# A change to a kernel

A Trainium2 kernel in Tile. Each change is traced through the code before it is run; then its result is given, and at the end why.

## The inputs

From the reference program:

~~~python
D_MODEL = 1024
BATCH = 1
SEQ = 256
DEPTH = 2
SSM_WIDTH = 512
SSM_GROUP = 16
SSM_GROUPS = SSM_WIDTH // SSM_GROUP
SSM_STATE = 64
LOG_DT_MIN = math.log(1e-3)
LOG_DT_MAX = math.log(1e-1)
ATTN_HEADS = 8
HEAD_DIM = 64
ATTN_WIDTH = ATTN_HEADS * HEAD_DIM
Q_BLOCK = 128
D_FF = 2816
FFN_RES = 0.5
N_SUB = 3
RMS_EPS = 1e-6
IN_WIDTH = SSM_WIDTH + 3 * ATTN_WIDTH + ATTN_HEADS + 2 * D_MODEL
kernel_name = "hybrid_s5_fox_macaron_adaln"
_drawn_inputs = setup_inputs
def setup_inputs(seed: int = 0) -> dict:
    key = jax.random.key(seed)
    ks = jax.random.split(key, 24)
    f32 = jnp.float32
    nrm = lambda k, shape, s: jax.random.normal(k, shape, f32) * s
    D, G, P, N = D_MODEL, SSM_GROUPS, SSM_STATE, SSM_GROUP
    a_im_init = jnp.pi * jnp.arange(P, dtype=f32)
    return {
        "x": nrm(ks[0], (BATCH, SEQ, D), 1.0),
        "c": nrm(ks[1], (BATCH, D), 1.0),
        "mod_w": nrm(ks[2], (DEPTH, D, N_SUB * 3 * D), 0.5 * D ** -0.5),
        "mod_b": nrm(ks[3], (DEPTH, N_SUB * 3 * D), 0.01),
        "norm_pre": 1.0 + nrm(ks[4], (DEPTH, N_SUB, D), 0.02),
        "norm_post": 1.0 + nrm(ks[5], (DEPTH, N_SUB, D), 0.02),
        "ffn_w_in": nrm(ks[6], (DEPTH, 2, D, 2 * D_FF), D ** -0.5),
        "ffn_w_out": nrm(ks[7], (DEPTH, 2, D_FF, D), D_FF ** -0.5),
        "mix_w_in": nrm(ks[8], (DEPTH, D, IN_WIDTH), D ** -0.5),
        "forget_b": 3.0 + nrm(ks[9], (DEPTH, ATTN_HEADS), 0.5),
        "ssm_a_re": -0.5 + nrm(ks[10], (DEPTH, G, P), 0.01),
        "ssm_a_im": a_im_init + nrm(ks[11], (DEPTH, G, P), 0.01),
        "ssm_log_dt": jax.random.uniform(ks[12], (DEPTH, G), f32, LOG_DT_MIN, LOG_DT_MAX),
        "ssm_b_re": nrm(ks[13], (DEPTH, G, P, N), (2 * N) ** -0.5),
        "ssm_b_im": nrm(ks[14], (DEPTH, G, P, N), (2 * N) ** -0.5),
        "ssm_c_re": nrm(ks[15], (DEPTH, G, N, P), (2 * P) ** -0.5),
        "ssm_c_im": nrm(ks[16], (DEPTH, G, N, P), (2 * P) ** -0.5),
        "ssm_d": nrm(ks[17], (DEPTH, SSM_WIDTH), 1.0),
        "glu_w": nrm(ks[18], (DEPTH, SSM_WIDTH, 2 * D), SSM_WIDTH ** -0.5),
        "attn_w_out": nrm(ks[19], (DEPTH, ATTN_WIDTH, D), ATTN_WIDTH ** -0.5),
        "mix_w_out": nrm(ks[20], (DEPTH, D, D), D ** -0.5),
    }
def setup_inputs(seed=0):
    import zlib
    import numpy as np
    out = dict(_drawn_inputs(seed))
    spreads = {}
    factors = {'mod_b': 2.841,
     'norm_pre': 4.477,
     'norm_post': 5.63,
     'ssm_a_re': 64.0,
     'ssm_a_im': 27.776,
     'ssm_log_dt': 30.368,
     'ssm_b_re': 38.92,
     'ssm_b_im': 39.496,
     'ssm_c_re': 37.52,
     'ssm_c_im': 38.72}
    for name, (base, spread) in spreads.items():
        noise = np.random.default_rng([zlib.crc32(name.encode()), seed]).standard_normal(out[name].shape)
        drawn = base * np.exp(spread * noise) if base else spread * noise
        out[name] = __import__('jax').numpy.asarray(drawn.astype(out[name].dtype))
    for name, factor in factors.items():
        out[name] = (out[name] * factor).astype(out[name].dtype)
    return out
~~~

## The kernel

This version passes the check below. Parts that the changes do not touch are left out, as marked.

~~~python
import inspect
import numpy as np
import concourse.bacc as bacc
import concourse.bass as bass
import concourse.tile as tile
from concourse import bass_utils, mybir
F32 = mybir.dt.float32
F32R = mybir.dt.float32r
I32 = mybir.dt.int32
AF = mybir.ActivationFunctionType
ALU = mybir.AluOpType
AX = mybir.AxisListType
P = 128
D = 1024
SEQ = 256
NL = 2
FF = 2816
NU = FF // 256
TAIL = 4
H = 8
DH = 64
EPS = 1e-6
ROOT = 32.0
NEG = -1e30
MAGIC = 12582912.0
RAW = 11
SLOTS = 42
AHEAD = 6
HELD = 4
DEEP = 10
SPREAD = ((0, -4), (14, -10), (4, -12))
HOLD = 0.6
KEPT = {"ffn": 10, "mix0": 7, "mix1": 23, "mix2": 22, "mix3": 14, "mix4": 11}
TABLES = (11, 8)
TICKS = (1, 2)
FIRST = 1
TURN = 0.8
SLACK = 0.3
HASTE = 0.9
NEAR = 1
LATER = 4
SCAN, GELU, MERGE, TR = 0.5, 0.95, 0.5, 1.5
ENG = {mybir.EngineType.PE, mybir.EngineType.DVE, mybir.EngineType.Activation, mybir.EngineType.SP, mybir.EngineType.Pool}
CHUNK = {"u": 0, "q": 512, "k": 1024, "v": 1536, "ga0": 2056, "ga1": 2568, "gb0": 3080, "gb1": 3592}
def sub_weights(l, s, first=False):
    if s != 1:
        f = s // 2
        fi = lambda i: [("fi", l, f, i, j) for j in range(4)]
        fo = lambda i: [("fo", l, f, 2 * i), ("fo", l, f, 2 * i + 1)]
        if first:
            out = []
            for i in range(4, NU):
                out += fo(i - 4) + fi(i)
        else:
            out = fi(0) + fi(1)
            for i in range(2, NU):
                out += fi(i)
                if i - 2 < NU - TAIL:
                    out += fo(i - 2)
        for i in range(NU - TAIL, NU):
            out += fo(i)
        return out
    out = []
    for c in ("v", "ga0", "q", "k", "u", "ga1", "gb0", "gb1"):
        out += [("mi", l, c, j) for j in range(4)]
    out += [("ao", l, k) for k in range(4)]
    for n in range(2):
        out += [("gl", l, n, k) for k in range(4)]
    out += [("mo", l, k) for k in range(8)]
    return out
def vec(l, s, r):
    return [("mod", l, s, r, b) for b in range(8)]
def stream_order():
    order = []
    first = [("mod", 0, 0, r, k) for k in range(8) for r in (1, 0)]
    order += first[0:2] + [("fi", 0, 0, 0, 0)] + first[2:4]
    for n in range(1, 16):
        order += [("fi", 0, 0, n % 4, n // 4)] + first[3 + n:4 + n]
    mods = [
        vec(0, 0, 2) + vec(0, 1, 1) + vec(0, 1, 0),
        vec(0, 2, 1) + vec(0, 2, 0) + vec(0, 1, 2),
        vec(1, 0, 1) + vec(1, 0, 0) + vec(0, 2, 2) + vec(1, 1, 1),
        vec(1, 1, 0) + vec(1, 0, 2) + vec(1, 1, 2),
        [],
        vec(1, 2, 2),
    ]
    mods[2] += vec(1, 2, 1) + vec(1, 2, 0)
    for g in range(6):
        l, s = divmod(g, 3)
        w = sub_weights(l, s, g == 0)
        m = mods[g]
        lo, hi = SPREAD[0 if g == 0 else 1 + s % 2]
        hi += len(w)
        at = [lo + (hi - lo) * i // len(m) for i in range(len(m))]
        n = 0
        for i, key in enumerate(w):
            while n < len(m) and at[n] <= i:
                order.append(m[n])
                n += 1
            order.append(key)
        assert n == len(m)
    return order
class Timed:
    def __init__(self, plan, name, eng):
        self.plan, self.name, self.eng = plan, name, eng
    def __getattr__(self, op):
        f = getattr(self.eng, op)
        def call(*a, **k):
            r = f(*a, **k)
            outs = [k.get("out", a[0] if a else None), k.get("accum_out")]
            aps = [x for x in (*a, *k.values()) if isinstance(x, bass.AP)]
            self.plan.issue(self.name, op, [x for x in outs if isinstance(x, bass.AP)], aps, a)
            return r
        return call
class Task:
    def __init__(self, plan, gen, rank):
        self.plan, self.gen, self.rank, self.done = plan, gen, rank, False
        plan.tasks.append(self)
        self.at = 0.0
        plan.run(self)
    def request(self):
        return self.eng, self.at
    def run(self):
        self.eng = None
        try:
            self.eng, *deps = next(self.gen)
            if self.eng == "wait":
                self.on = deps[0]
            else:
                self.at = self.plan.ready(deps)
        except StopIteration:
            self.done, self.eng = True, None
            self.at = max(self.plan.clk[e] for e in ("dve", "act")) + self.plan.LATENCY
            self.plan.tasks.remove(self)
class Plan:
    LATENCY = 0.2
    DRAIN = 0.12
    SETS = {AF.Silu: 0, AF.Exp: 1, AF.Gelu_apprx_tanh: 2}
    def __init__(self):
        self.clk = dict.fromkeys(("pe", "dve", "act", "pool", "dma"), 0.0)
        self.times, self.tasks, self.untimed = {}, [], set()
        self.busy = False
        self.floor, self.set, self.last = None, 0, set()
    def ready(self, deps, eng=None):
        at = lambda t, e: 0.0 if e == eng else t
        return max((d if isinstance(d, float) else at(*self.times.get(d.tensor.name, (0.0, eng))) for d in deps),
                   default=0.0)
    def cost(self, eng, op, outs, aps):
        n = max(x.free_size() for x in (outs or aps))
        if eng == "pe":
            if op == "transpose":
                return 0.107
            r = aps[-1]
            c = r.free_size() / 2400
            return max(c, 0.107) if r.dtype == F32R else max(4 * c, 0.214)
        if eng == "dve":
            return 0.07 + n / 960
        if eng == "act":
            return (0.1 if len(aps) < 3 else 0.18) + n / 1200
        if eng == "pool":
            return 0.4 + n / 400
        return n * 4 * P / 360e3
    def issue(self, eng, op, outs, aps, args=()):
        t = max(self.clk[eng], self.ready([x for x in aps if x.tensor.name not in self.untimed], eng))
        if eng == "dma":
            t = max(t, self.clk["pe"] if self.floor is None else self.floor)
        if eng == "dve":
            if any(x.tensor.name in self.last for x in aps[len(outs):]):
                t += self.DRAIN
            self.last = {x.tensor.name for x in outs}
        t += self.cost(eng, op, outs, aps)
        if eng == "act":
            new = self.SETS.get(args[2], self.set)
            t += 1.28 * (new != self.set)
            self.set = new
        self.clk[eng] = t
        for x in outs:
            self.times[x.tensor.name] = t + (2.0 if eng == "dma" else self.LATENCY), eng
        if eng == "pe":
            self.pace()
    def run(self, task):
        busy, self.busy = self.busy, True
        task.run()
        self.busy = busy
    def pick(self, until):
        now = self.clk["pe"]
        best, soon = None, {}
        for t in sorted(self.tasks, key=lambda t: t.rank):
            eng, at = t.request()
            if eng == "wait" and t.on.done:
                return t
            if eng in (None, "pe", "wait"):
                continue
            at = max(at, self.clk[eng])
            if t.rank <= 0:
                soon[eng] = min(at, soon.get(eng, at))
            elif soon.get(eng, 1e9) < max(at, now) + HOLD:
                continue
            at = max(at, now)
            if at <= until and (best is None or at < best[0]):
                best = at, t
        return best and best[1]
    def pace(self):
        while not self.busy:
            t = self.pick(self.clk["pe"])
            if t is None:
                return
            self.run(t)
    def advance(self, cond):
        while not cond():
            t = self.pick(1e9)
            assert t is not None
            self.run(t)
    def finish(self, task):
        while not task.done:
            if task.eng == "pe":
                self.clk["pe"] = max(self.clk["pe"], task.at)
                self.run(task)
            elif task.eng == "wait":
                self.finish(task.on)
                self.run(task)
            else:
                self.advance(lambda: task.done or task.eng in ("pe", "wait"))
    def tick(self, most=9):
        for t in list(self.tasks):
            eng, at = t.request()
            if eng == "pe" and at <= self.clk["pe"] + 0.2 and most:
                self.run(t)
                most -= 1
class Part:
    def __init__(self, plan, request, run, rank):
        self.request, self.run, self.get_rank = request, run, rank
        plan.tasks.append(self)
    rank = property(lambda self: self.get_rank())
class Later:
    def __init__(self, plan, vector):
        self.plan, self.vector, self.ops = plan, vector, []
    def __getattr__(self, op):
        return lambda *a, **k: self.ops.append((getattr(self.vector, op), a, k))
    def run(self):
        end = 0.0
        while self.ops:
            if self.plan.clk["dve"] >= end:
                yield "dve",
                end = self.plan.clk["dve"] + TURN
            f, a, k = self.ops.pop(0)
            f(*a, **k)
            f = a = k = None
    def mix(self, a, b):
        na, nb = len(a), len(b)
        i = j = 0
        while i < na or j < nb:
            if j == nb or i < na and i * nb <= j * na:
                self.ops.append(a[i])
                i += 1
            else:
                self.ops.append(b[j])
                j += 1
    def take(self):
        ops, self.ops = self.ops, []
        return ops
class Stream:
    def __init__(self, kb, ws, order):
        self.kb, self.ws, self.order, self.plan = kb, ws, order, kb.plan
        self.dma = 0
        self.kept = KEPT["ffn"]
        self.hurry, self.over = None, []
        self.raw, self.mods, self.split = [], [], []
        self.live, self.fresh = {}, set()
        ahead = lambda: 0.4 if len(self.fresh) < NEAR else 1 if len(self.fresh) < AHEAD else 4
        Part(self.plan, self.hi_at, self.hi, ahead)
        Part(self.plan, self.lo_at, self.lo, ahead)
        Part(self.plan, self.mod_at, self.mod, self.mod_rank)
    def pump(self, most=None):
        kb, most = self.kb, most or RAW
        while self.dma < len(self.order) and len(self.raw) + len(self.mods) < most and self.used() < self.room():
            key = self.order[self.dma]
            t = kb.r4(f"raw{self.dma}")
            self.plan.floor = self.over[-DEEP] if len(self.over) >= DEEP else 0.0
            kb.nc.sync.dma_start(t, self.ws[self.dma])
            self.plan.floor = None
            (self.mods if key[0] == "mod" else self.raw).append((key, t))
            self.dma += 1
    def used(self):
        return len(self.raw) + len(self.mods) + 2 * (len(self.live) + len(self.split))
    def room(self):
        return SLOTS - self.kept - (TABLES[self.kb.stage] if self.kb.stage is not None else 0)
    def hi_at(self):
        if not self.raw or self.used() >= self.room() and len(self.fresh) + len(self.split) > 1:
            return None, 0.0
        return "act", self.plan.ready([self.raw[0][1]])
    def hi(self):
        key, t = self.raw.pop(0)
        hi = self.kb.r4("hi", F32R)
        self.kb.nc.scalar.activation(hi, t, AF.Copy)
        self.split.append((key, t, hi))
        self.pump()
    def lo_at(self):
        return ("dve", self.plan.ready([self.split[0][2]])) if self.split else (None, 0.0)
    def lo(self):
        key, t, hi = self.split.pop(0)
        lo = self.kb.r4("lo", F32R)
        self.kb.nc.vector.tensor_tensor(lo, t, hi, op=ALU.subtract)
        self.live[key] = hi, lo
        self.fresh.add(key)
        self.over.append(self.plan.clk["dve"])
    def mod_at(self):
        return ("dve", self.plan.ready([self.mods[0][1]])) if self.mods else (None, 0.0)
    def mod_rank(self):
        if self.mods and self.mods[0][0][1:3] == (0, 0) and self.mods[0][0][4] < FIRST:
            return 0
        return self.hurry if self.hurry is not None else 1 if len(self.mods) >= HELD else 3
    def mod(self):
        self.kb.mod_piece(*self.mods.pop(0))
        self.over.append(self.plan.clk["dve"])
        self.pump()
    def need(self, key):
        if key not in self.live:
            self.plan.advance(lambda: key in self.live)
        self.fresh.discard(key)
        return self.live[key]
    def done(self, key):
        del self.live[key]
        self.pump()
class Engines:
    def __init__(self, plan, nc):
        self.tensor = Timed(plan, "pe", nc.tensor)
        self.vector = Timed(plan, "dve", nc.vector)
        self.scalar = Timed(plan, "act", nc.scalar)
        self.gpsimd = Timed(plan, "pool", nc.gpsimd)
        self.sync = Timed(plan, "dma", nc.sync)
        self.raw = nc
class Kern:
    def __init__(self, tc, I, out, order):
        self.plan = Plan()
        self.tc, self.nc, self.I, self.out = tc, Engines(self.plan, tc.nc), I, out
        self.rows, self.vecs, self.xr, self.stage, self.bt = {}, {0, 1}, {}, None, None
        self.order = order
        self.n = 0
    def r4(self, name, dtype=F32, shape=(P, D)):
        self.n += 1
        return self.r4p.tile(list(shape), dtype, tag="r4", name=f"{name}_{self.n}")
    def sm(self, name, w=16):
        self.n += 1
        return self.smp.tile([P, 16], F32, tag="sm", name=f"{name}_{self.n}")[:, 0:w]
    def psum(self, name):
        self.n += 1
        return self.psp.tile([P, D], F32, tag="ps", name=f"{name}_{self.n}")
    def task(self, gen, rank=0):
        return Task(self.plan, gen, rank)
    def finish(self, task):
        self.plan.finish(task)
    def tick(self, most=9):
        self.plan.tick(most)
    def mm3(self, out, lh, ll, rh, rl, first, last):
        mm = self.nc.tensor.matmul
        mm(out, lh, rh, start=first, stop=False)
        mm(out, lh, rl, start=False, stop=False)
        mm(out, ll, rh, start=False, stop=last)
# ... lines 360 to 377 left out
    def mod_finish(self, l, s, r, bs):
        v = self.nc.vector
        i, n = 9 * l + 3 * s + r, 3 * l + s
        at = lambda t, k: t[:, 8 * k + bs.start:8 * k + bs.stop]
        col = at(self.mc, i)
        v.tensor_tensor(col, col, at(self.mb, i), op=ALU.add)
        if r == 1:
            v.scalar_tensor_tensor(col, col, 1.0, at(self.npre, n), op0=ALU.add, op1=ALU.mult)
        elif r == 2:
            v.scalar_tensor_tensor(col, col, 1.0 if s == 1 else 0.5, at(self.npost, n), op0=ALU.mult, op1=ALU.mult)
    def mod_rows(self, i):
        nc = self.nc
        n = 8 if i == 17 else 24
        yield "pe", self.plan.clk["dve"] + 0.2
        ps = self.psum("gT")
        nc.tensor.transpose(ps[0:n, 0:P], self.mc[:, 8 * i:8 * i + n], self.ident)
        t = self.r4("gT")
        nc.vector.tensor_copy(t[0:n, 0:P], ps[0:n, 0:P])
        nc.sync.dma_start(self.scr[("g", i)], t[0:n, 0:P])
# ... lines 397 to 409 left out
    def sumsq(self, src, junk, name):
        ss = self.sm(name)
        self.nc.scalar.activation(junk, src, AF.Square, accum_out=ss[:, 0:1])
        return ss
    def rstd(self, ss):
        g = self.nc.gpsimd
        g.tensor_scalar(ss[:, 1:2], ss[:, 0:1], D * EPS, None, op0=ALU.add)
        g.tensor_tensor(ss[:, 2:3], ss[:, 1:2], self.mhalf, op=ALU.pow)
        return ss[:, 2:3]
    def chain(self, m, y, rows, xn):
# ... lines 420 to 427 left out
        nc.vector.scalar_tensor_tensor(self.x[m], t, r, self.x[m], op0=ALU.mult, op1=ALU.add)
        if len(rows) == 1:
            nc.sync.dma_start(self.out[m], self.x[m])
            return
# ... lines 432 to 435 left out
    def x_need(self, m, k):
        if (m, k) not in self.xr:
            self.plan.advance(lambda: (m, k) in self.xr)
        return self.xr[m, k]
    def x_parts(self, m, k):
        for i in (0, 1) if m is None else (m,):
            t = self.x_need(i, k)
            self.plan.clk["pe"] = max(self.plan.clk["pe"], t)
        i = slice(0, 2) if m is None else m
        return self.xh[:, i, k, :], self.xl[:, i, k, :]
    def x_done(self, m, k):
        self.xr[m, k] = self.plan.clk["dve"] + self.plan.LATENCY
# ... lines 448 to 459 left out
        def split():
            for k in range(8):
                yield "dve", hi[k]
                sl = slice(k * P, k * P + P)
                nc.vector.scalar_tensor_tensor(self.xl[:, m, k, :], pt[:, sl], self.mc[:, c + k:c + k + 1],
                                               self.xh[:, m, k, :], op0=ALU.add, op1=ALU.subtract)
                self.x_done(m, k)
# ... lines 467 to 499 left out
    def ffn_in(self, units):
        l, f = self.l, self.s // 2
        pss = {i: self.psum(f"f{i}") for i in units}
        for j in range(4):
            for i in units:
# ... lines 505 to 514 left out
                if j == 3:
                    self.ht[i] = self.task(self.ffn_act(i, pss.pop(i)))
                elif len(units) == 1 and i > 5 and j in TICKS and self.settled(i - 1):
                    self.tick(1)
                self.st.done(key)
# ... lines 520 to 532 left out
    def settled(self, i):
        t = self.ht.get(i)
        return not isinstance(t, Task) or t.done
    def unit(self, i):
        if isinstance(self.ht[i], Task):
            self.finish(self.ht[i])
        return self.ht[i]
# ... lines 540 to 560 left out
        def act():
            hm = h[:, 256 * m:256 * m + 256]
            yield "act", ps
            nc.scalar.activation(hm, o[:, 0:256], AF.Silu)
            yield "dve", h
            nc.vector.tensor_tensor(hm, hm, o[:, 256:512], op=ALU.mult)
# ... lines 567 to 577 left out
        def split():
            ht = self.r4("ht", F32R)
            src = ps.rearrange("p (m f t) -> p m f t", m=2, f=4)[:, :, 0:2, :]
            hi, lo = (ht[:, 512 * c:512 * c + 512].rearrange("p (f m t) -> p m f t", f=2, m=2) for c in range(2))
            yield "act", ps
            nc.scalar.activation(hi, src, AF.Copy)
            yield "dve", ht
            nc.vector.tensor_tensor(lo, src, hi, op=ALU.subtract)
            self.ht[i] = ht
        self.ht[i] = self.task(split())
    def out_piece(self, y, lh, ll, w, first, last):
        mm = self.nc.tensor.matmul
        wh, wl = w
        for n in range(2):
            mm(y[:, 512 * n:512 * n + 512], lh, wh[:, 512 * n:512 * n + 512], start=first, stop=False)
        for n in range(2):
            mm(y[:, 512 * n:512 * n + 512], lh, wl[:, 512 * n:512 * n + 512], start=False, stop=False)
        for n in range(2):
            mm(y[:, 512 * n:512 * n + 512], ll, wh[:, 512 * n:512 * n + 512], start=False, stop=last)
    def ffn_out(self, i, ms):
        l, f = self.l, self.s // 2
        ht = self.unit(i)
        for c in range(2):
            key = ("fo", l, f, 2 * i + c)
            w = self.st.need(key)
            if c == 1 and len(ms) == 2:
                self.tick()
            for m in ms:
# ... lines 606 to 612 left out
    def ffn_begin(self, hook):
        self.fps, self.ht = {}, {}
        self.ffn_nat(0, 0)
        self.ffn_nat(1, 0, hook)
    def ffn_outs(self, i):
        if i == 0:
            self.y = [self.psum("y0"), self.psum("y1")]
        self.ffn_out(i, [0, 1])
# ... lines 621 to 651 left out
    def ffn_tail(self, m, hook=None):
        if m == 1 and hook is None:
            self.ffn_end(self.last)
            return
        for i in range(NU - TAIL, NU):
            self.ffn_out(i, [m])
            if hook and i > NU - TAIL:
                hook(i == NU - 1)
# ... lines 660 to 693 left out
    def end_half(self, n, y, t, ss, row):
        nc = self.nc
        w = slice(512 * n, 512 * n + 512)
        yield "act", y
        nc.scalar.activation(t[:, w], y, AF.Square, accum_out=ss[n][:, 0:1])
        yield "dve", y, row
        nc.vector.tensor_tensor(t[:, w], y, row[:, w], op=ALU.mult)
# ... lines 701 to 748 left out
    def mix_vg(self, m, hook=None):
        nc = self.nc
        h = slice(512 * m, 512 * m + 512)
        for c, ps in zip(("v", "ga0"), self.pvg):
            self.proj_nat(ps[:, h], c, m, hook if c == "ga0" else None)
            if c == "v":
                nc.scalar.activation(self.v[:, h], ps[:, h], AF.Copy)
            else:
                nc.scalar.activation(self.sga[0][:, h], ps[:, h], AF.Tanh, scale=0.5)
    def mix_begin(self, hook):
        self.st.kept = KEPT["mix0"]
        self.v = self.r4("v")
        self.pvg = [self.psum(c) for c in ("v", "ga0")]
        self.sga = [self.r4("sga0")]
        self.sgb = []
        self.mix_vg(0, hook)
    def gates(self, c, tiles):
        ps = self.psum(c)
        yield from self.proj_both(ps, c)
        t = self.r4(c)
        self.nc.scalar.activation(t, ps, AF.Tanh, scale=0.5)
        tiles.append(t)
    def fill(self, cond, begun=False):
        while self.fillers and not cond() and (self.begun() or not begun):
            self.fill_one()
    def fill_one(self):
        if next(self.fillers[0], True):
            self.fillers.pop(0)
    def begun(self):
        return self.fillers and inspect.getgeneratorstate(self.fillers[0]) == inspect.GEN_SUSPENDED
    def past(self, task):
        return lambda: task.done and task.at <= self.plan.clk["pe"] + SLACK
    def there(self, *tiles):
        return lambda: self.plan.ready(tiles) <= self.plan.clk["pe"] + SLACK
    def scratch_in(self, name, key):
        t = self.r4(name)
        self.nc.sync.dma_start(t, self.scr[key])
        return t
# ... lines 787 to 805 left out
        def transposes(j):
            if j == 1:
                for m in range(2):
                    nc.tensor.transpose(pf[:, 512 + 8 * m:520 + 8 * m], ft[0:8, P * m:P * m + P], self.ident[0:8, 0:8])
                forget.append(self.task(self.log_sigmoid(pf[:, 512:528], lf)))
# ... lines 811 to 847 left out
        self.at = self.r4("ath", F32R), self.r4("atl", F32R)
# ... lines 849 to 890 left out
        def chunks(dt, u):
            ys.append(self.psum("ys"))
            for j in range(16):
                mm(ys[0][:, 64 * j:64 * j + 64], dt[j // 8][:, sl(j)], u[:, 64 * j:64 * j + 64],
                   start=j % 8 == 0, stop=False)
            yield True
# ... lines 897 to 935 left out
        self.at = self.nb = self.v = None
# ... lines 937 to 960 left out
    def load_tables(self):
        bt = [[self.scratch_in("bt", ("bt", self.l, c, h)) for h in range(2)] for c in range(2)]
        dt = [self.r4("d") for h in range(2)]
        for h in range(2):
            j = 16 * self.l + 8 * h
            self.nc.sync.dma_start(dt[h].rearrange("p (j x) -> p j x", j=8), self.scr["d"][:, j:j + 8, :])
        self.bt = bt, dt
        self.st.kept = KEPT["mix1"]
# ... lines 969 to 981 left out
    def forget_rows(self, ps):
        nc = self.nc
        nc.tensor.transpose(ps[0:16, 512:640], self.cq, self.ident)
        ct = self.r4("cumt")
        nc.vector.tensor_scalar(ct[0:16, 0:P], ps[0:16, 512:640], -1.0, None, op0=ALU.mult)
        row = self.scr[("nb", self.l)]
        nc.sync.dma_start(row, ct[0:16, 0:P])
        flat = row.rearrange("(m h) s -> m (h s)", m=2)
        self.nb = [self.r4(n) for n in ("nbd0", "nbp", "nbd1")]
        nc.sync.dma_start(self.nb[1], flat[0:1, :].to_broadcast([P, D]))
        nc.sync.dma_start(self.nb[2], flat[1:2, :].to_broadcast([P, D]))
    def gate_b(self, m, yb):
        for n in range(2):
            yield "dve", yb
            sb = self.sgb[n][:, 512 * m:512 * m + 512]
            self.nc.vector.scalar_tensor_tensor(sb, sb, 1.0, yb[:, 512 * n:512 * n + 512], op0=ALU.add, op1=ALU.mult)
    def merge(self, n, z):
        nc = self.nc
        for m, ps in z.items():
            yield "act", ps
            t = self.r4("tz")[:, 0:512]
            sa, sb = (g[n][:, 512 * m:512 * m + 512] for g in (self.sga, self.sgb))
            nc.scalar.activation(t, ps[:, 512:1024], AF.Tanh, scale=0.5)
            yield "dve", t
            nc.vector.scalar_tensor_tensor(t, t, 1.0, ps[:, 0:512], op0=ALU.add, op1=ALU.mult)
            nc.vector.scalar_tensor_tensor(sa, sa, 1.0, t, op0=ALU.add, op1=ALU.mult)
            nc.vector.scalar_tensor_tensor(sa, sa, 0.5, sb, op0=ALU.mult, op1=ALU.add)
# ... lines 1009 to 1024 left out
    def log_sigmoid(self, ps, out):
# ... lines 1026 to 1030 left out
        ps = None
        v.scalar_tensor_tensor(a, x, -1.0, x, op0=ALU.mult, op1=ALU.max)
        yield from v.run()
        yield "act", a
# ... lines 1035 to 1047 left out
    def mask_nb(self):
        tt = self.nc.vector.tensor_tensor
        d0, p, d1 = (t.rearrange("p (h s) -> p h s", h=H) for t in self.nb)
        mask = self.mask[:, None, :].to_broadcast([P, H, P])
        for o, i in ((d0, p), (d1, d1)):
            yield "dve", i
            tt(o, i, mask, op=ALU.add)
    def scan(self, vr, vi, cs, out):
# ... lines 1056 to 1069 left out
        while ops:
            o, a, b, op = ops.pop(0)
            self.inputs = len(ops) > 8
            yield "dve", a, b
            if op is None:
# ... lines 1075 to 1105 left out
    def softmax(self, jt, ps, lg):
# ... lines 1107 to 1118 left out
        lv = lg.rearrange("p (h s) -> p h s", h=2)
        nc.vector.tensor_reduce(st[:, 0:2], lv[:, :, 0:128], op=ALU.max, axis=AX.X)
        nc.vector.tensor_reduce(st[:, 2:4], lv[:, :, 128:384], op=ALU.max, axis=AX.X)
        nc.vector.tensor_scalar(st[:, 4:8], st[:, 0:4], -1.0, None, op0=ALU.mult)
        yield "act", st
# ... lines 1124 to 1136 left out
    def probs_t(self, sc):
        nc = self.nc
        ps, lg, softmax = sc
        self.finish(softmax)
        for h in range(2):
            for b in range(3):
                o = slice(512 * h + 128 * b, 512 * h + 128 * b + 128)
                nc.tensor.transpose(ps[:, o], lg[:, o], self.ident)
        v2 = lambda t: t.rearrange("p (h s) -> p h s", h=2)[:, :, 0:384]
        nc.scalar.activation(v2(lg), v2(ps), AF.Copy)
# ... lines 1147 to 1156 left out
        def split():
            src = ps.rearrange("p (m t) -> p m t", m=2)[:, :, 384:512]
            oh, ol = (t[:, 256 * jt:256 * jt + 256].rearrange("p (m t) -> p m t", m=2) for t in self.at)
            yield "act", ps
            nc.scalar.activation(oh, src, AF.Copy)
            yield "dve", self.plan.clk["act"] + self.plan.LATENCY
            nc.vector.tensor_tensor(ol, src, oh, op=ALU.subtract)
        return self.task(split(), 0.2)
    def s5_scalars(self):
        v = Later(self.plan, self.nc.vector)
        W = 32
        T = self.r4("s5t").rearrange("p (n w) -> p n w", w=W)
        used = [0]
        def new():
            used[0] += 1
            return T[:, used[0] - 1, :]
# ... lines 1173 to 1175 left out
        A, S, M = ALU.add, ALU.subtract, ALU.mult
        are, aim, ldt = (self.s5p[:, i, :] for i in range(3))
# ... lines 1178 to 1180 left out
        def exp(out, x):
            k, r, p, t4 = x1, x2, x3, x4
            ts(r, x, -87.0, ALU.max, 88.0, ALU.min)
            ts(k, r, 1.4426950408889634, M, MAGIC + 127.0, A)
            ts(t4, k, MAGIC + 127.0, S)
# ... lines 1186 to 1197 left out
        def part1():
            ts(lre, are, -1e-4, ALU.min)
            exp(dt, ldt)
        def part1e():
            tt(e, lre, dt, M)
            exp(e, e)
        def part2():
# ... lines 1205 to 1213 left out
            stt(mm_, t3, -4.0, k, M, A)
            stt(t3, mm_, -1.0, mm_, M, ALU.max)
            ts(t4, t3, -1.0, M, 2.0, A)
            ts(t3, t3, -1.0, M, 1.0, A)
# ... lines 1218 to 1234 left out
        def cmul(ore, oim, a, b, t1=t1, t2=t2, t3=t3, t4=t4):
            tt(t1, a[0], b[0], M)
            tt(t2, a[1], b[1], M)
            tt(t3, a[0], b[1], M)
            tt(t4, a[1], b[0], M)
            tt(ore, t1, t2, S)
            tt(oim, t3, t4, A)
        LP, NP_, LI = self.spw[:, 0], self.spw[:, 1], self.spw[:, 2]
        def neg(o, a):
            ts(o, a, -1.0, M)
        def powers(i):
            return LP[:, i, :], LI[:, i, :]
# ... lines 1247 to 1285 left out
        def part6():
            for n, src in enumerate((LP, LI, self.spw[:, 3])):
                for i in range(3):
                    v.tensor_copy(self.srv[:, n, i, :], src[:, 2 - i, :])
        def part(*fs):
            for f in fs:
                f()
            return v.take()
# ... lines 1294 to 1298 left out
        v.mix(b, c)
        v.mix(d, e_)
        yield from v.run()
    def s5_w(self, l):
        v = Later(self.plan, self.nc.vector)
        M, A, S = ALU.mult, ALU.add, ALU.subtract
        c, s, tm = self.r4("wc"), self.r4("ws"), self.r4("wt")
        cv, sv = (t.rearrange("p (j c) -> p j c", j=16) for t in (c, s))
        p = self.r4("pw")[:, 0:256].rearrange("p (n j) -> p n j", j=16)
        v.memset(cv[:, :, 0:1], 1.0)
        v.memset(sv[:, :, 0:1], 0.0)
        tt = lambda o, a, b, op: v.tensor_tensor(o, a, b, op=op)
        pr, pi = self.sw4[:, 0, 16 * l:16 * l + 16], self.sw4[:, 1, 16 * l:16 * l + 16]
        done = v.take()
        for i in range(6):
            n = 1 << i
            br, bi = (a[:, :, None].to_broadcast([P, 16, n]) for a in (pr, pi))
            t = tm[:, 0:16 * n].rearrange("p (j c) -> p j c", j=16)
            t2 = tm[:, 512:512 + 16 * n].rearrange("p (j c) -> p j c", j=16)
            c0, s0 = cv[:, :, 0:n], sv[:, :, 0:n]
            c1, s1 = cv[:, :, n:2 * n], sv[:, :, n:2 * n]
            tt(c1, c0, br, M)
            tt(t, s0, bi, M)
            tt(s1, c0, bi, M)
            tt(t2, s0, br, M)
            tt(c1, c1, t, S)
            tt(s1, s1, t2, A)
            large = v.take()
            if i < 5:
                a, b, x, y = (p[:, 4 * (i % 2) + d, :] for d in range(4))
                tt(x, pr, pr, M)
                tt(y, pi, pi, M)
                tt(b, pr, pi, M)
                tt(a, x, y, S)
                tt(b, b, b, A)
                tt(x, a, a, M)
                tt(y, b, b, M)
                tt(x, x, y, A)
                v.tensor_scalar(x, x, -0.5, 1.5, op0=M, op1=A)
                tt(a, a, x, M)
                tt(b, b, x, M)
                pr, pi = a, b
            small = v.take()
            v.mix(large, small)
            done += v.take()
        v.ops = done
        yield from v.run()
        self.spill(("w", l, 0), c)
        self.spill(("w", l, 1), s)
        self.stage = None
    def spill(self, key, t, cols=slice(0, D)):
        self.nc.sync.dma_start(self.scr[key][:, cols], t)
    def expand(self, dst, src, neg=0):
        for g in range(2):
            yield "act", src
            self.nc.scalar.activation(dst[:, :, :, g, :], src, AF.Copy, scale=self.half[:, 2 * neg + g:2 * neg + g + 1])
    def s5_load(self, l):
        self.bc = self.r4("bc")
        self.nc.sync.dma_start(self.bc, self.I["s5bc"][l])
    def s5_b(self, l):
        v = self.nc.vector
        M, A = ALU.mult, ALU.add
        bb, tm = self.r4("bb"), self.r4("bt")
        v3 = lambda t, c: t[:, 256 * c:256 * c + 256].rearrange("p (j n) -> p j n", j=16)
        sh = [P, 16, 16]
        q = [self.sq[:, i, 16 * l:16 * l + 16, None].to_broadcast(sh) for i in range(3)]
        br, bi, t = v3(self.bc, 0), v3(self.bc, 1), v3(tm, 0)
        r, i = v3(bb, 0), v3(bb, 1)
        yield "dve", self.bc
        v.tensor_tensor(r, br, q[0], op=M)
        v.tensor_tensor(t, bi, q[2], op=M)
        v.tensor_tensor(r, r, t, op=A)
        yield "dve",
        v.tensor_tensor(i, br, q[1], op=M)
        v.tensor_tensor(t, bi, q[0], op=M)
        v.tensor_tensor(i, i, t, op=A)
        out = [self.r4(n).rearrange("p (j s n) -> p j s n", j=16, s=4) for n in ("bpr", "bpi")]
        yield from self.powers(out, 0, 3, (r, i), [self.srv[:, n, :, 16 * l:16 * l + 16] for n in (0, 2, 1, 0)], tm)
        yield "dve",
        for c, src in ((0, r), (1, i)):
            v.tensor_copy(out[c][:, :, 3, :], src)
        self.bd = []
        for c in range(2):
            self.bd.append([])
            for h in range(2):
                d = self.r4("bd")
                yield from self.expand(d.rearrange("p (j s g n) -> p j s g n", j=8, s=4, g=2),
                                       out[c][:, 8 * h:8 * h + 8])
                self.bd[c].append(d)
    def powers(self, out, s0, n, src, pw, tm):
        tt = self.nc.vector.tensor_tensor
        sh = [P, 16, n, 16]
        t = tm[:, 0:256 * n].rearrange("p (j s n) -> p j s n", j=16, s=n)
        w = [a.rearrange("p s j -> p j s")[:, :, :, None].to_broadcast(sh) for a in pw]
        v = [a[:, :, None, :].to_broadcast(sh) for a in src]
        for c in range(2):
            o = out[c][:, :, s0:s0 + n, :]
            yield "dve",
            tt(o, v[0], w[2 * c], op=ALU.mult)
            yield "dve",
            tt(t, v[1], w[2 * c + 1], op=ALU.mult)
            yield "dve",
            tt(o, o, t, op=ALU.add)
    def s5_bt(self, l):
        nc = self.nc
        for c in range(2):
            for h in range(2):
                yield "pe", self.bd[c][h]
                ps = self.psum("bT")
                for j in range(8):
                    s = slice(P * j, P * j + P)
                    nc.tensor.transpose(ps[:, s], self.bd[c][h][:, s], self.ident)
                t = self.r4("bT")
                nc.scalar.activation(t, ps, AF.Copy)
                self.spill(("bt", l, c, h), t)
                ps = t = None
    def s5_c(self, l):
        v3 = lambda c: self.bc[:, 512 + 256 * c:768 + 256 * c].rearrange("p (j n) -> p j n", j=16)
        self.cp = [self.r4(n).rearrange("p (j s n) -> p j s n", j=16, s=4) for n in ("cpr", "cpi")]
        yield from self.powers(self.cp, 0, 4, (v3(0), v3(1)), [self.spw[:, n, :, 16 * l:16 * l + 16] for n in (0, 3, 3, 1)],
                    self.r4("ct"))
    def s5_cq(self, l, qd):
        cd = []
        for c in range(2):
            d = self.r4("cd")[:, 0:640].rearrange("p (j s g n) -> p j s g n", j=4, s=5, g=2)
            src = self.bc[:, 512 + 256 * c:768 + 256 * c].rearrange("p (j s n) -> p j s n", j=16, s=1)
            js = slice(4 * qd, 4 * qd + 4)
            yield from self.expand(d[:, :, 0:1], src[:, js], neg=c)
            yield from self.expand(d[:, :, 1:5], self.cp[c][:, js])
            cd.append(d)
        for c, d in enumerate(cd):
            o = self.scr[("c", l, c, qd // 2)].rearrange("p (j x) -> p j x", j=8)[:, 4 * (qd % 2):4 * (qd % 2) + 4, :]
            self.nc.sync.dma_start(o, d[:, :, 1:5].rearrange("p j s g n -> p j (s g n)"))
        return cd
    def s5_d(self, l, qd, kt, bd, cd):
        nc = self.nc
        mm = nc.tensor.matmul
        yield "pe", *cd
        ps = self.psum("D")
        for j in range(4):
            jj = 4 * qd + j
            for c in range(2):
                lhs = bd[c][jj // 8][:, P * (jj % 8) + 96:P * (jj % 8) + 128]
                mm(ps[32 * j:32 * j + 32, 0:P], lhs, cd[c][:, j, 0:4].rearrange("p s g n -> p (s g n)"),
                   start=c == 0, stop=c == 1)
        k = kt[:, P * qd:P * qd + P]
        nc.scalar.activation(k, ps[:, 0:P], AF.Copy)
        ps = None
        yield "dve", kt
        nc.vector.scalar_tensor_tensor(k[:, 0:32], self.consts["i32"], self.consts["dsk"][:, 4 * l + qd:4 * l + qd + 1],
                                       k[:, 0:32], op0=ALU.mult, op1=ALU.add)
    def s5_place(self, l, kt):
        k = kt.rearrange("p (q x) -> p q x", q=4)
        d = self.scr["d"][:, 16 * l:16 * l + 16, :].rearrange("p (q j) x -> p q j x", q=4)
        for s in range(4):
            for j in range(4):
                self.nc.sync.dma_start(d[32 * s:32 * s + 32, :, j, 32 * s:], k[32 * j:32 * j + 32, :, 0:P - 32 * s])
    def s5_tables(self, l):
        if l == 0:
            z = self.r4("zero")
            self.nc.gpsimd.memset(z[:, 0:96], 0.0)
            for s in range(1, 4):
                self.nc.sync.dma_start(self.scr["d"][32 * s:32 * s + 32, :, 0:32 * s],
                                       z[32 * s:32 * s + 32, None, 0:32 * s].to_broadcast([32, 32, 32 * s]))
            z = None
            yield "wait", self.scalars
        self.stage = 0
        self.s5_load(l)
        yield from self.s5_b(l)
        bt = self.task(self.s5_bt(l), self.tables.rank)
        yield from self.s5_c(l)
        kt = self.r4("kt")[:, 0:512]
        ds = []
        for q in range(4):
            if q > 1:
                yield "wait", ds[q - 2]
            cd = yield from self.s5_cq(l, q)
            ds.append(self.task(self.s5_d(l, q, kt, self.bd, cd), self.tables.rank))
            cd = None
        for t in (*ds[2:], bt):
            yield "wait", t
        self.s5_place(l, kt)
        kt = self.bd = self.cp = self.bc = None
        if self.s == 1:
            self.load_tables()
        self.stage = 1
        self.phases = self.task(self.s5_w(l), self.tables.rank)
    def run(self):
        tc, nc, I = self.tc, self.nc, self.I
        pool = tc.tile_pool
        with (tc.manual_schedule(engines=ENG), pool(name="cst", bufs=1) as cst, pool(name="r4p", bufs=SLOTS) as self.r4p,
              pool(name="smp", bufs=16) as self.smp,
              pool(name="psp", bufs=4, space=bass.MemoryType.PSUM) as self.psp):
            self.mhalf = cst.tile([P, 1], F32, name="mhalf")
            self.x = [cst.tile([P, D], F32, name=f"x{m}") for m in range(2)]
            self.xh = cst.tile([P, 2, 8, P], F32R, name="xh")
            self.xl = cst.tile([P, 2, 8, P], F32R, name="xl")
            self.crow = cst.tile([P, D], F32, name="crow")
            self.ident = cst.tile([P, P], F32, name="ident")
            cols = cst.tile([P, 244], F32, name="cols")
            small = cst.tile([P, 56], F32, name="small")
            cm = cst.tile([P, 3, P], F32, name="cm")
            self.s5p = cst.tile([P, 3, 32], F32, name="s5p")
            self.spw = cst.tile([P, 4, 4, 32], F32, name="spw")
            self.srv = cst.tile([P, 3, 3, 32], F32, name="srv")
            self.sq = cst.tile([P, 3, 32], F32, name="sq")
            self.sw4 = cst.tile([P, 2, 32], F32, name="sw4")
            self.sr4 = cst.tile([P, 2, 16], F32, name="sr4")
            self.mc = cst.tile([P, 144], F32, name="mc")
            self.plan.untimed = {t.tensor.name for t in (self.xh, self.xl, self.mc)}
            wfh = cst.tile([P, 2, 64], F32R, name="wfh")
            wfl = cst.tile([P, 2, 64], F32R, name="wfl")
            crow, one = self.r4("c0"), self.r4("one")
            nc.sync.dma_start(crow[0:1, :], I["c"])
            nc.sync.dma_start(self.x[0], I["x"][0])
            nc.sync.dma_start(self.ident, I["cm"][:, 3, :])
            nc.sync.dma_start(self.x[1], I["x"][1])
            self.st = Stream(self, I["ws"], self.order)
            self.st.pump(2)
            nc.sync.dma_start(cols, I["cols"])
            nc.sync.dma_start(self.s5p, I["s5p"])
            self.st.pump()
            self.mb, self.npre, self.npost = cols[:, 0:144], cols[:, 144:192], cols[:, 192:240]
            self.half = cols[:, 240:244]
            self.consts = {"dsk": small[:, 0:8], "fb": small[:, 8:24], "i32": small[:, 24:56]}
            self.tri, self.ones, self.mask = (cm[:, i, :] for i in range(3))
            nc.gpsimd.memset(self.mhalf, -0.5)
            self.scr = {"d": tc.dram_tile([P, 32, P], F32, name="sd")}
            for l in range(2):
                for h in range(2):
                    for c in range(2):
                        self.scr[("bt", l, c, h)] = tc.dram_tile([P, D], F32, name=f"sbt{l}{c}{h}")
                        self.scr[("c", l, c, h)] = tc.dram_tile([P, D], F32, name=f"sc{l}{c}{h}")
                    self.scr[("w", l, h)] = tc.dram_tile([P, D], F32, name=f"sw{l}{h}")
                self.scr[("nb", l)] = tc.dram_tile([16, P], F32, name=f"snb{l}")
                for r in range(3):
                    i = 9 * l + 3 * r + 2
                    self.scr[("g", i)] = tc.dram_tile([8 if i == 17 else 24, P], F32, name=f"sg{i}")
            self.plan.busy = True
            nc.gpsimd.memset(one[0:1, 0:P], 1.0)
            nc.scalar.activation(self.crow[:, 0:1], self.mhalf, AF.Silu)
            ps = self.psum("c")
            for h in range(2):
                nc.tensor.matmul(ps[:, 512 * h:512 * h + 512], one[0:1, 0:P], crow[0:1, 512 * h:512 * h + 512],
                                 start=True, stop=True)
            xn = [self.r4("xn") for m in range(2)]
            ss = [self.sumsq(self.x[0], xn[0], "ssx"), self.sm("ssx")]
            nc.scalar.activation(self.crow, ps, AF.Silu)
            nc.vector.scalar_tensor_tensor(xn[1], self.x[1], 1.0, self.x[1], op0=ALU.mult, op1=ALU.mult,
                                           accum_out=ss[1][:, 0:1])
            pt = [self.psum("xnt").rearrange("p (k m t) -> p k m t", k=4, m=2) for _ in range(2)]
            for m in range(2):
                r = self.rstd(ss[m])
                nc.vector.tensor_scalar(xn[m], self.x[m], r, None, op0=ALU.mult)
                for k in range(8):
                    nc.tensor.transpose(pt[k // 4][:, k % 4, m, :], xn[m][:, k * P:k * P + P], self.ident)
            self.xnt = [self.r4("xnt").rearrange("p (k m t) -> p k m t", k=4, m=2) for _ in range(2)]
            def keep(h, src):
                yield "act", src
                nc.scalar.activation(self.xnt[h], src, AF.Copy)
            for h in range(2):
                self.task(keep(h, pt[h]), h)
            nc.gpsimd.tensor_scalar(cols[:, 144:240], cols[:, 144:240], ROOT, None, op0=ALU.mult)
            ss = ps = pt = xn = crow = one = None
            self.plan.busy = False
            nc.sync.dma_start(small, I["small"])
            nc.sync.dma_start(cm, I["cm"][:, 0:3, :])
            def forget_w():
                wf = self.r4("wf")[:, 0:128].rearrange("p (l n) -> p l n", l=2)
                nc.sync.dma_start(wf, I["wf"])
                yield "act", wf
                nc.scalar.activation(wfh, wf, AF.Copy)
                yield "dve", wfh
                nc.vector.tensor_tensor(wfl, wf, wfh, op=ALU.subtract)
            self.forget_w = forget_w
            self.scalars = self.task(self.s5_scalars(), TR)
            for l in range(2):
                self.consts[f"wf{l}"] = wfh[:, l, :], wfl[:, l, :]
            xn = [None, None]
            for g in range(6):
                self.l, self.s = l, s = divmod(g, 3)
                nxt = divmod(g + 1, 3) if g < 5 else None
                begin, body, tail = ((self.ffn_begin, self.ffn_body if g else self.ffn_first, self.ffn_tail) if s != 1 else
                                     (self.mix_begin, self.mix_body, self.mix_tail))
                if g:
                    begin(self.hook(chain, lambda: self.pre_split(1, xn[1], l, s)))
                body()
                if s == 0 and l == 1:
                    self.finish(self.tables)
                    self.finish(self.phases)
                rows = self.load_rows()
                self.st.kept = KEPT["ffn"]
                self.last = rows[0] if nxt is None else None
                tail(0)
                xn = [self.r4(f"xn{m}") for m in range(2)]
                chain = self.task(self.chain(0, self.y[0], rows, xn[0]))
                tail(1, self.hook(chain, lambda: self.pre_split(0, xn[0], *nxt)) if nxt else None)
                if nxt:
                    chain = self.task(self.chain(1, self.y[1], rows, xn[1]))
                self.y = rows = None
            self.finish(chain)
    def hook(self, task, go):
        state = [False]
        def call(last):
            if state[0]:
                return
            if not last and not (task.done and task.at <= self.plan.clk["pe"]):
                return
            self.finish(task)
            go()
            state[0] = True
        return call
def piece(a, key):
    kind, l = key[0], key[1]
    if kind == "mod":
        _, _, s, r, k = key
        v = 3 * s + r
        return a["mod_w"][l, :, D * v + P * k:D * v + P * k + P].T
    if kind == "fi":
        _, _, f, i, j = key
        w = a["ffn_w_in"][l, f, 256 * j:256 * j + 256].reshape(2, P, 2, FF)[:, :, :, 256 * i:256 * i + 256]
        return w.transpose(1, 0, 2, 3).reshape(P, D)
    if kind == "fo":
        _, _, f, k = key
        return a["ffn_w_out"][l, f, P * k:P * k + P]
    if kind == "mi":
        _, _, c, j = key
        w = a["mix_w_in"][l, 256 * j:256 * j + 256, CHUNK[c]:CHUNK[c] + 512].reshape(2, P, 512)
        return w.transpose(1, 0, 2).reshape(P, D)
    if kind == "gl":
        _, _, n, k = key
        w = a["glu_w"][l, P * k:P * k + P].reshape(P, 2, D)[:, :, 512 * n:512 * n + 512]
        return w.reshape(P, D)
    name = "attn_w_out" if kind == "ao" else "mix_w_out"
    k = key[2]
    return a[name][l, P * k:P * k + P]
def layout(a, order):
    f32 = np.float32
    ws = np.empty((len(order), P, D), f32)
    for i, key in enumerate(order):
        ws[i] = piece(a, key)
    col = lambda t, n: t.reshape(n, 8, P).transpose(2, 0, 1).reshape(P, 8 * n)
    i = np.arange(P)
    half = np.stack([i < 64, i >= 64], axis=1).astype(f32)
    cols = np.concatenate([col(a["mod_b"], 18), col(a["norm_pre"], 6), col(a["norm_post"], 6), half, -half], axis=1)
    small = np.empty((P, 56), f32)
    small[:, 0:8] = a["ssm_d"].reshape(8, P).T
    small[:, 8:24] = a["forget_b"].reshape(1, 16)
    small[:, 24:56] = np.tile(np.eye(32), (4, 1))
    cm = np.stack([i[:, None] <= i[None, :], np.ones((P, P)),
                   np.where(i[None, :] <= i[:, None], 0.0, NEG), np.eye(P)], axis=1).astype(f32)
    gp = lambda t: t.reshape(NL, 16, P).transpose(2, 0, 1).reshape(P, 32)
    ldt = np.broadcast_to(a["ssm_log_dt"][:, :, None], (NL, 32, 64))
    s5p = np.stack([gp(a["ssm_a_re"]), gp(a["ssm_a_im"]), gp(ldt)], axis=1)
    wf = a["mix_w_in"][:, :, 2048:2056].reshape(NL, 8, P, 8).transpose(2, 0, 1, 3).reshape(P, NL, 64)
    bt = lambda t: t.reshape(NL, 16, P, 16).transpose(0, 2, 1, 3).reshape(NL, P, 256)
    ct = lambda t: bt(np.ascontiguousarray(t.transpose(0, 1, 3, 2)))
    s5bc = np.concatenate([bt(a["ssm_b_re"]), bt(a["ssm_b_im"]), ct(a["ssm_c_re"]), ct(a["ssm_c_im"])], axis=2)
    out = {
        "ws": ws, "small": small, "cols": cols, "cm": cm, "s5p": s5p, "wf": wf, "c": a["c"],
        "x": a["x"].reshape(2, P, D), "s5bc": s5bc,
    }
    return {k: np.ascontiguousarray(v, dtype=f32) for k, v in out.items()}
def kernel(**inputs):
    a = {k: np.asarray(v) for k, v in inputs.items()}
    order = stream_order()
    ins = layout(a, order)
    nc = bacc.Bacc("TRN2", target_bir_lowering=False, num_devices=1)
    I = {k: nc.dram_tensor(k, list(v.shape), F32, kind="ExternalInput").ap() for k, v in ins.items()}
    out = nc.dram_tensor("out", [2, P, D], F32, kind="ExternalOutput")
    with tile.TileContext(nc) as tc:
        Kern(tc, I, out.ap(), order).run()
    if not nc.is_finalized():
        nc.finalize()
    res = bass_utils.run_bass_kernel_spmd(nc, [ins], [0])
    return np.asarray(res.results[0]["out"]).reshape(1, SEQ, D)
~~~

## The check

Each version is built for the chip and then run in the instruction-level simulator with its race detector on. The run must end, and the outputs must be finite and agree with the reference within bounds. A version can fail by a data race, a semaphore race, a deadlock, NaN or inf, wrong values, a read of memory that it has not written, or a refusal by the build. The simulator fills memory that was never written with NaN and refuses most reads of bytes that still belong to an earlier tile. Tile gives a tile its slot at its first write; tiles of one tag take their slots in the order in which the code first writes them, while other ready work may be reordered; a deadlock over slots is found when the kernel is built.

## Change 1, to the kernel above

~~~diff
--- before.py
+++ after.py
@@ -134,7 +134,7 @@
             self.plan.tasks.remove(self)
 class Plan:
     LATENCY = 0.2
-    DRAIN = 0.12
+    DRAIN = 0.03
     SETS = {AF.Silu: 0, AF.Exp: 1, AF.Gelu_apprx_tanh: 2}
     def __init__(self):
         self.clk = dict.fromkeys(("pe", "dve", "act", "pool", "dma"), 0.0)
@@ -149,14 +149,14 @@
         n = max(x.free_size() for x in (outs or aps))
         if eng == "pe":
             if op == "transpose":
-                return 0.107
+                return 0.109
             r = aps[-1]
             c = r.free_size() / 2400
-            return max(c, 0.107) if r.dtype == F32R else max(4 * c, 0.214)
+            return c + 0.0125 if r.dtype == F32R else max(4 * c, 0.224)
         if eng == "dve":
-            return 0.07 + n / 960
+            return 0.155 + n / 960
         if eng == "act":
-            return (0.1 if len(aps) < 3 else 0.18) + n / 1200
+            return (0.19 if len(aps) < 3 else 0.28) + n / 1200
         if eng == "pool":
             return 0.4 + n / 400
         return n * 4 * P / 360e3
@@ -1461,6 +1461,7 @@
                 self.nc.sync.dma_start(self.scr["d"][32 * s:32 * s + 32, :, 0:32 * s],
                                        z[32 * s:32 * s + 32, None, 0:32 * s].to_broadcast([32, 32, 32 * s]))
             z = None
+            self.stage = 0
             yield "wait", self.scalars
         self.stage = 0
         self.s5_load(l)
@@ -1489,7 +1490,6 @@
         with (tc.manual_schedule(engines=ENG), pool(name="cst", bufs=1) as cst, pool(name="r4p", bufs=SLOTS) as self.r4p,
               pool(name="smp", bufs=16) as self.smp,
               pool(name="psp", bufs=4, space=bass.MemoryType.PSUM) as self.psp):
-            self.mhalf = cst.tile([P, 1], F32, name="mhalf")
             self.x = [cst.tile([P, D], F32, name=f"x{m}") for m in range(2)]
             self.xh = cst.tile([P, 2, 8, P], F32R, name="xh")
             self.xl = cst.tile([P, 2, 8, P], F32R, name="xl")
@@ -1506,8 +1506,10 @@
             self.sr4 = cst.tile([P, 2, 16], F32, name="sr4")
             self.mc = cst.tile([P, 144], F32, name="mc")
             self.plan.untimed = {t.tensor.name for t in (self.xh, self.xl, self.mc)}
+            self.mhalf = cst.tile([P, 1], F32, name="mhalf")
             wfh = cst.tile([P, 2, 64], F32R, name="wfh")
             wfl = cst.tile([P, 2, 64], F32R, name="wfl")
+            cst.tile([P, 8], F32, name="pad")
             crow, one = self.r4("c0"), self.r4("one")
             nc.sync.dma_start(crow[0:1, :], I["c"])
             nc.sync.dma_start(self.x[0], I["x"][0])
~~~

### Trace

1. The diff, hunk by hunk.
 - `DRAIN` 0.12 to 0.03: a number in `Plan.issue`; no buffer.
 - `cost`: PE transpose 0.109; F32R matmul `c + 0.0125`; other matmul floor 0.224; DVE base 0.155; ACT base 0.19 or 0.28. These steer code order only.
 - `s5_tables`, l == 0: `self.stage = 0` before `yield "wait", self.scalars`; touches `Stream.room()` and so tag `r4`.
 - `run`: `mhalf` [P,1] is created after `mc`; an unassigned `pad` [P,8] is created after `wfl`; pool `cst`.

2. Do the new costs reach an instruction operand? `issue` runs after `r = f(*a, **k)` and writes only `clk`, `times`, `last` and `set`. `pick`, `ready`, `past` and `there` read them to choose the next generator. Take an F32R matmul over 512 columns: 512/2400 = 0.2133, formerly 0.2133, now 0.2258. One over 128 columns: formerly 0.107, now 0.0533 + 0.0125 = 0.0658. All costs stay positive, so clocks rise. The emitted order changes, with no operand change.

3. Can a different order read a value before its writer is emitted? The hard dependencies are gates on state. `need` advances until `key in self.live`; `x_need` advances until `(m, k) in self.xr`; `probs_t` calls `self.finish(softmax)`; `s5_tables` waits on `self.scalars`, on `ds[q - 2]`, and on `(*ds[2:], bt)` before `s5_place`. In `s5_b`, the reads of `sq` and `srv` follow the scalars wait. In `s5_w`, reads of `sw4` start after that too. Within one generator, program order fixes writer before reader. Time-only yields such as `yield "dve", hi[k]` choose when, and the producer was already issued. For `keep(h, pt[h])` the eight transposes per m are emitted first. Tile derives the semaphores from the accesses, so the new order gets its own waits. The gates in `mod_piece`, `ffn_first` and `mix_tail` are left out.

4. Does early `stage = 0` starve the stream? `room()` = 42 - 10 - 11 = 21 with `KEPT["ffn"]`, against 31 before, during the wait on scalars. Suppose 11 raw tiles and live 10 at the switch: `used()` = 31. `pump` issues nothing. With tiles in `raw`, `hi_at` returns None only if `used >= room` and `fresh + split > 1`. Each `done` drops 2: after five, `used` = 21; after six, 19 and `pump` loads again. Mods remain pickable, since `mod_at` has no room test.

5. Could `need(key)` hit `assert t is not None` there? That takes a key still in `raw` or not yet loaded, with two other fresh keys and a full room. Keys leave `raw` in stream order. The early part interleaves units (`("fi", 0, 0, n % 4, n // 4)`). 3 live weights are 6 tiles, plus 11 raw = 17, below 21, so `hi` is allowed. With 5 live, 21 is reached only if raw stays at 11, and every taken raw tile lowers that term. At an oversized switch (31) the live set already runs ten keys ahead. The exact loop in `ffn_first` is left out; nothing printed yields the assertion.

6. Does `stage` get cleared or overwritten wrongly? After scalars, `self.stage = 0` again, then `self.stage = 1`, then `s5_w` sets None. The second write is idempotent. `room` tests `self.kb.stage is not None`. For l == 1 the branch is skipped. The direction matters: while scalars finish, the reservation of 11 slots is made before `bc`, `bb`, `bt`, `bpr`, `bpi` take theirs, so fewer stream tiles occupy them. The z tile is dropped before it.

7. Can the new order overrun 42 slots or 4 PSUM slots? Kept numbers are constants and `pump` counts its own tiles. Table tiles are bounded by waits (`if q > 1: yield "wait", ds[q - 2]`), not clocks. The slots of `bT` are freed once its last accesses, the copy and the spill, are done. Task-side tiles (`tz`, `ht`, `gT`) depend on how many tasks overlap; part of that is left out. This is possible trouble, not a demonstrated one.

8. Space, in bytes per partition, 32-byte padded: x 8192, xh 8192, xl 8192, crow 4096, ident 512, cols 992, small 224, cm 1536, s5p 384, spw 2048, srv 1152, sq 384, sw4 256, sr4 128, mc 576, wfh and wfl 1024, mhalf 32, pad 32 = 37952. Add r4 42 * 4096 = 172032 and sm 16 * 64 = 1024: 211008. The Trainium skill's SBUF page leaves about 208 KiB = 212992. It fits by about 1,800.

9. `mhalf`: is it written before read? `nc.gpsimd.memset(self.mhalf, -0.5)` comes after both the old and the new creation place and before `activation(self.crow[:, 0:1], self.mhalf, ...)`. `untimed` names only xh, xl, mc. `pad` has an explicit name, no writer and no reader; no NaN can be read from it.

10. Weighing: operands, dtypes and bounds are unchanged. The riskiest part is the reshuffled allocation order of `r4` and `ps` under new clocks, closed in print by `room()` and the wait on `ds[q - 2]`; the hidden bodies leave a residue, which would surface as a slot deadlock in the build. The forecast is a pass.

Verdict before the run: it passes the check (chance of passing: 79 in 100).

### Result

The version passed the check. It also gave the right result on a Trainium2 chip.

## Why change 1 passed

A near version deadlocked:

~~~text
DeadlockException: Deadlock detected!
Tile bpi_396_2667 (needed by I-2671, InstTensorTensor from kernel.py::109) is waiting for a slot of tag 'r4' of pool 'r4p' (bufs=42); all of that tag's slots are held by bb_393_2658, bc_392_2656, bpr_395_2666, bt_394_2659, hi_341_2348, hi_350_2408, hi_353_2418, hi_358_2447, hi_365_2519, hi_367_2527, hi_370_2539, hi_374_2555, hi_377_2567, hi_380_2579, hi_382_2588, hi_386_2606, lo_357_2442, lo_360_2460, lo_361_2468, lo_363_2512, lo_372_2544, lo_373_2552, raw128_343_2374, raw129_351_2410, raw131_359_2449, raw133_366_2521, raw134_368_2529, raw136_371_2541, raw138_376_2565, raw139_378_2569, raw141_ [cut]
[cut]
~~~

From that version to this one:

~~~diff
--- before.py
+++ after.py
@@ -1462,4 +1462,5 @@
                                        z[32 * s:32 * s + 32, None, 0:32 * s].to_broadcast([32, 32, 32 * s]))
             z = None
+            self.stage = 0
             yield "wait", self.scalars
         self.stage = 0
@@ -1509,4 +1510,5 @@
             wfh = cst.tile([P, 2, 64], F32R, name="wfh")
             wfl = cst.tile([P, 2, 64], F32R, name="wfl")
+            cst.tile([P, 8], F32, name="pad")
             crow, one = self.r4("c0"), self.r4("one")
             nc.sync.dma_start(crow[0:1, :], I["c"])
~~~

The weak place is the handover of tag `r4` slots from the weight stream to the S5 tables. `room()` is `SLOTS - self.kept` less `TABLES[self.kb.stage]`. With `KEPT["ffn"]` it is 42 - 10 = 32 while `stage` is None, and 42 - 10 - 11 = 21 at stage 0. It stops `pump` from loading and, with more than one key fresh or split, `hi_at` from offering a split; it takes back no tile that is already held.

The near version lacks only the early `self.stage = 0` and the pad. There the limit fell after `yield "wait", self.scalars`, and `s5_load` and `s5_b` took tiles at once. Its message shows `bc`, `bb`, `bt` and `bpr` held, `bpi` waiting, and the printed part of the other holders is all `hi`, `lo` and `raw` tiles (the list is cut). The pad is in pool `cst` and takes no `r4` slot.

Here `self.stage = 0` precedes the wait, so the stream can drain towards 21 while the scalars run. That gives the table tiles their slots in this emitted order. The deciding rule, from the code, is that where `manual_schedule` fixes the order and only work behind the waiting write would free a slot, enough held tiles must drain before the table tiles are taken, which the early reservation gives here; the message confirms the slot rule. The kernel before the change passed without the early line; likely its older cost numbers gave an emission order with fewer stream tiles at that moment, which was not run separately.

The trace in hindsight. Step 6 decided it: "the reservation of 11 slots is made before `bc`, `bb`, `bt`, `bpr`, `bpi` take theirs". It did not show that the new costs make this line necessary. Step 4 is false in "against 31 before": 42 - 10 is 32. It is also false in "after six, 19 and `pump` loads again": with 11 raw tiles `pump` is still stopped by `len(self.raw) + len(self.mods) < most`, since `RAW` is 11, until `hi` or `mod` takes one. Step 5's "every taken raw tile lowers that term" gives no relief, because `hi` moves the key to `split`, which counts double in `used()`, so `used()` rises by one. Step 7 left slot overrun as "possible trouble" and rested partly on left-out lines; step 10 credited `room()` and the wait on `ds[q - 2]`, but `bpi` is created before any `ds` exists, so that wait cannot protect it. Steps 3 and 5 also rested on left-out bodies. Step 8's sum recounts to 211008 bytes, about 1,800 below the limit of about 208 KiB. The result settles, for this emitted order, the doubts on slots and on the `need` assertion.

To carry over. When a change to a planner's cost numbers reorders emission, check that each slot reservation is made early enough for tiles already held to drain, since a limit like `room()` only stops new tiles from being taken.
